# Retuned pacing between layers and in the expert loop: lagged expert-weight loads in the last layer, clock-keeping matmuls spread over the gathered rows, and a later slot for one half of an output projection

A Trainium2 kernel in raw Bass, reviewed for correctness before it was run.

## The reference

~~~python
import math
import jax, jax.numpy as jnp
from jax import lax
import numpy as np
D_MODEL = 1024
BATCH = 1
SEQ = 256
DEPTH = 2
GRID_W = 64
CTX_LEN = 256
HEAD_DIM = 64
A_HEADS = 8
A_KV_HEADS = 2
ROPE_THETA = 10000.0
Q_BLOCK = 128
B_HEADS = 4
WIN_ROWS_MAX = 8
WIN_COLS = 16
C_CH = 256
C_SHORT = 3
C_POS_BANDS = 16
C_POS_DIM = 2 * C_POS_BANDS + 1
C_FILTER_HIDDEN = 64
C_DECAY_TARGET = 1e-2
C_FAST_DECAY = 0.3
C_SLOW_DECAY = 1.5
A_W = A_HEADS * HEAD_DIM
A_KV_W = A_KV_HEADS * HEAD_DIM
B_W = B_HEADS * HEAD_DIM
MIX_W = A_W + B_W + C_CH
A_Q0 = 0
A_K0 = A_Q0 + A_W
A_V0 = A_K0 + A_KV_W
B_Q0 = A_V0 + A_KV_W
B_K0 = B_Q0 + B_W
B_V0 = B_K0 + B_W
C0 = B_V0 + B_W
PROJ_W = C0 + 3 * C_CH
N_EXPERTS = 64
TOP_K = 8
N_GROUPS = 8
TOPK_GROUPS = 4
EXPERT_HIDDEN = 128
SHARED_HIDDEN = 256
ROUTED_SCALE = 2.5
DN_ALPHA = (2 * DEPTH) ** 0.25
DN_BETA = (8 * DEPTH) ** -0.25
LN_EPS = 1e-6
RMS_EPS = 1e-6
kernel_name = "hybrid_dit_gqa_natten_hyena_moe"
F32 = jnp.float32
def layer_norm(x, g=None, b=None):
    xf = x.astype(F32)
    mu = jnp.mean(xf, -1, keepdims=True)
    var = jnp.mean(jnp.square(xf - mu), -1, keepdims=True)
    y = (xf - mu) * lax.rsqrt(var + LN_EPS)
    if g is not None:
        y = y * g.astype(F32) + b.astype(F32)
    return y.astype(x.dtype)
def rms_norm(x, g):
    xf = x.astype(F32)
    y = xf * lax.rsqrt(jnp.mean(jnp.square(xf), -1, keepdims=True) + RMS_EPS) * g.astype(F32)
    return y.astype(x.dtype)
def ada_modulation(cvec, w, b):
    m = jax.nn.silu(cvec) @ w + b
    return jnp.split(m, 6, axis=-1)
def modulate(x, shift, scale):
    return layer_norm(x) * (1 + scale) + shift
def to_heads(t, n):
    return t.reshape(t.shape[:-1] + (n, HEAD_DIM))
def axial_rope(n_tok):
    t = jnp.arange(n_tok)
    row = (t // GRID_W).astype(F32)
    col = (t % GRID_W).astype(F32)
    half = HEAD_DIM // 2
    inv = ROPE_THETA ** (-jnp.arange(0, half, 2, dtype=F32) / half)
    ang = jnp.concatenate([row[:, None] * inv, col[:, None] * inv], -1)
    return jnp.cos(ang), jnp.sin(ang)
def apply_rope(x, cos, sin):
    xf = x.astype(F32)
    x1, x2 = xf[..., 0::2], xf[..., 1::2]
    out = jnp.stack([x1 * cos - x2 * sin, x1 * sin + x2 * cos], -1).reshape(x.shape)
    return out.astype(x.dtype)
def dense_attention(q, k, v):
    bsz, lq, h, dh = q.shape
    g = k.shape[2]
    qg = q.reshape(bsz, lq, g, h // g, dh)
    s = jnp.einsum('bqgrd,bkgd->bgrqk', qg, k).astype(F32) * (dh ** -0.5)
    p = jax.nn.softmax(s, -1).astype(v.dtype)
    o = jnp.einsum('bgrqk,bkgd->bqgrd', p, v)
    return o.reshape(bsz, lq, h * dh)
def gqa_latent(q, k, v, k_ctx, v_ctx):
    bsz, n = q.shape[:2]
    nb = n // Q_BLOCK
    rep = A_HEADS // A_KV_HEADS
    kk = jnp.concatenate([k_ctx, k], 1)
    vv = jnp.concatenate([v_ctx, v], 1)
    qb = q.reshape(bsz, nb, Q_BLOCK, A_KV_HEADS, rep, HEAD_DIM).transpose(1, 0, 3, 4, 2, 5)
    scale = HEAD_DIM ** -0.5
    def block(qi):
        s = jnp.einsum('bgrqd,bkgd->bgrqk', qi, kk).astype(F32) * scale
        p = jax.nn.softmax(s, -1).astype(vv.dtype)
        return jnp.einsum('bgrqk,bkgd->bgrqd', p, vv)
    o = lax.map(block, qb)
    return o.transpose(1, 0, 4, 2, 3, 5).reshape(bsz, n, A_W)
def neighbourhood_attention(q, k, v, k_ctx, v_ctx, rpb):
    bsz, n = q.shape[:2]
    rows = n // GRID_W
    wr = min(WIN_ROWS_MAX, rows)
    grid = lambda t: t.reshape(bsz, rows, GRID_W, B_HEADS, HEAD_DIM)
    qg, kg, vg = grid(q), grid(k), grid(v)
    col = np.arange(GRID_W)
    col_start = np.clip(col - WIN_COLS // 2, 0, GRID_W - WIN_COLS)
    col_idx = col_start[:, None] + np.arange(WIN_COLS)[None, :]
    dc = col_idx - col[:, None] + WIN_COLS - 1
    scale = HEAD_DIM ** -0.5
    n_win = wr * WIN_COLS
    def row_block(r):
        rs = jnp.clip(r - wr // 2, 0, rows - wr)
        qr = lax.dynamic_index_in_dim(qg, r, axis=1, keepdims=False)
        kr = lax.dynamic_slice_in_dim(kg, rs, wr, axis=1)
        vr = lax.dynamic_slice_in_dim(vg, rs, wr, axis=1)
        kw = kr[:, :, col_idx]
        vw = vr[:, :, col_idx]
        dr = rs + jnp.arange(wr) - r + WIN_ROWS_MAX - 1
        bias = rpb[:, dr[None, :, None], dc[:, None, :]].astype(F32)
        s_win = jnp.einsum('bqhd,biqjhd->bhqij', qr, kw).astype(F32) * scale + bias[None]
        s_ctx = jnp.einsum('bqhd,bkhd->bhqk', qr, k_ctx).astype(F32) * scale
        s = jnp.concatenate([s_win.reshape(bsz, B_HEADS, GRID_W, n_win), s_ctx], -1)
        p = jax.nn.softmax(s, -1).astype(v.dtype)
        p_win = p[..., :n_win].reshape(bsz, B_HEADS, GRID_W, wr, WIN_COLS)
        p_ctx = p[..., n_win:]
        return (jnp.einsum('bhqij,biqjhd->bqhd', p_win, vw)
                + jnp.einsum('bhqk,bkhd->bqhd', p_ctx, v_ctx))
    o = lax.map(row_block, jnp.arange(rows))
    return o.transpose(1, 0, 2, 3, 4).reshape(bsz, n, B_W)
def short_conv(z, w, b):
    n = z.shape[1]
    p = C_SHORT // 2
    zp = jnp.pad(z, ((0, 0), (p, C_SHORT - 1 - p), (0, 0)))
    return sum(zp[:, i:i + n] * w[i] for i in range(C_SHORT)) + b
def implicit_filters(n, w1, b1, w2, b2, w3, freq):
    t = jnp.linspace(0.0, 1.0, n, dtype=F32)[:, None]
    w = 2 * math.pi * jnp.arange(n, dtype=F32)[:, None] / n
    f = jnp.linspace(1e-4, C_POS_BANDS - 1, C_POS_BANDS, dtype=F32)[None]
    z = jnp.concatenate([t, jnp.cos(f * w), -jnp.sin(f * w)], -1)
    h = jnp.sin(freq[0].astype(F32) * (z @ w1.astype(F32) + b1.astype(F32)))
    h = jnp.sin(freq[1].astype(F32) * (h @ w2.astype(F32) + b2.astype(F32)))
    h = h @ w3.astype(F32)
    lo = math.log(C_DECAY_TARGET) / C_SLOW_DECAY
    hi = math.log(C_DECAY_TARGET) / C_FAST_DECAY
    deltas = jnp.abs(jnp.linspace(lo, hi, C_CH, dtype=F32))
    decay = jnp.exp(-t * deltas[None])
    return h[:, :C_CH] * decay, h[:, C_CH:] * decay
def bidir_long_conv(u, hf, hb):
    n = u.shape[1]
    k = jnp.concatenate([hf, jnp.zeros((1, C_CH), F32), hb[1:][::-1]], 0)
    kf = jnp.fft.rfft(k, n=2 * n, axis=0)
    uf = jnp.fft.rfft(u.astype(F32), n=2 * n, axis=1)
    y = jnp.fft.irfft(uf * kf[None], n=2 * n, axis=1)[:, :n]
    return y.astype(u.dtype)
def hyena_mixer(z, conv_w, conv_b, f_w1, f_b1, f_w2, f_b2, f_w3, freq, skip):
    n = z.shape[1]
    z = short_conv(z, conv_w, conv_b)
    x0, x1, v = jnp.split(z, 3, axis=-1)
    hf, hb = implicit_filters(n, f_w1, f_b1, f_w2, f_b2, f_w3, freq)
    u = v * x1
    y = bidir_long_conv(u, hf, hb) + u * skip
    return y * x0
def moe_ffn(h, rw, rb, w1, w3, w2, sw1, sw3, sw2):
    t = h.shape[0]
    scores = jax.nn.sigmoid((h @ rw).astype(F32))
    sel = scores + rb.astype(F32)
    grp = sel.reshape(t, N_GROUPS, N_EXPERTS // N_GROUPS)
    gscore = lax.top_k(grp, 2)[0].sum(-1)
    _, gidx = lax.top_k(gscore, TOPK_GROUPS)
    gmask = jax.nn.one_hot(gidx, N_GROUPS, dtype=F32).sum(1) > 0
    emask = jnp.repeat(gmask, N_EXPERTS // N_GROUPS, axis=1)
    _, eidx = lax.top_k(jnp.where(emask, sel, -jnp.inf), TOP_K)
    wsel = jnp.take_along_axis(scores, eidx, -1)
    wsel = wsel / jnp.sum(wsel, -1, keepdims=True) * ROUTED_SCALE
    gate = jnp.sum(jax.nn.one_hot(eidx, N_EXPERTS, dtype=F32) * wsel[..., None], 1)
    a = jnp.einsum('td,edh->teh', h, w1)
    b = jnp.einsum('td,edh->teh', h, w3)
    act = (jax.nn.silu(a) * b * gate[..., None].astype(h.dtype))
    routed = jnp.einsum('teh,ehd->td', act, w2)
    shared = (jax.nn.silu(h @ sw1) * (h @ sw3)) @ sw2
    return (routed + shared).astype(h.dtype)
def moe_per_sample(h, rw, rb, w1, w3, w2, sw1, sw3, sw2):
    return lax.map(lambda hs: moe_ffn(hs, rw, rb, w1, w3, w2, sw1, sw3, sw2), h)
def setup_inputs(seed: int = 0) -> dict:
    key = jax.random.key(seed)
    ks = iter(jax.random.split(key, 40))
    nrm = lambda shape, s: jax.random.normal(next(ks), shape, F32) * s
    D = D_MODEL
    L = DEPTH
    return {
        "x": nrm((BATCH, SEQ, D), 1.0),
        "c": nrm((BATCH, D), 1.0),
        "ctx": nrm((BATCH, CTX_LEN, D), 1.0),
        "c_ctx": nrm((D,), 1.0),
        "ada_w": nrm((L, D, 6 * D), 0.5 * D ** -0.5),
        "ada_b": nrm((L, 6 * D), 0.02),
        "w_in": nrm((L, D, PROJ_W), D ** -0.5),
        "q_gain": 1.0 + nrm((L, HEAD_DIM), 0.05),
        "k_gain": 1.0 + nrm((L, HEAD_DIM), 0.05),
        "nat_rpb": nrm((L, B_HEADS, 2 * WIN_ROWS_MAX - 1, 2 * WIN_COLS - 1), 0.1),
        "hy_conv_w": nrm((L, C_SHORT, 3 * C_CH), 0.5),
        "hy_conv_b": nrm((L, 3 * C_CH), 0.02),
        "hy_f_w1": nrm((L, C_POS_DIM, C_FILTER_HIDDEN), C_POS_DIM ** -0.5),
        "hy_f_b1": nrm((L, C_FILTER_HIDDEN), 0.1),
        "hy_f_w2": nrm((L, C_FILTER_HIDDEN, C_FILTER_HIDDEN), C_FILTER_HIDDEN ** -0.5),
        "hy_f_b2": nrm((L, C_FILTER_HIDDEN), 0.1),
        "hy_f_w3": nrm((L, C_FILTER_HIDDEN, 2 * C_CH), 0.01),
        "hy_freq": 1.0 + nrm((L, 2, C_FILTER_HIDDEN), 0.1),
        "hy_skip": nrm((L, C_CH), 0.5),
        "w_out": nrm((L, MIX_W, D), DN_BETA * MIX_W ** -0.5),
        "ln1_g": 1.0 + nrm((L, D), 0.05),
        "ln1_b": nrm((L, D), 0.02),
        "router_w": nrm((L, D, N_EXPERTS), D ** -0.5),
        "router_b": nrm((L, N_EXPERTS), 0.01),
        "exp_w1": nrm((L, N_EXPERTS, D, EXPERT_HIDDEN), D ** -0.5),
        "exp_w3": nrm((L, N_EXPERTS, D, EXPERT_HIDDEN), D ** -0.5),
        "exp_w2": nrm((L, N_EXPERTS, EXPERT_HIDDEN, D), DN_BETA * EXPERT_HIDDEN ** -0.5),
        "sh_w1": nrm((L, D, SHARED_HIDDEN), D ** -0.5),
        "sh_w3": nrm((L, D, SHARED_HIDDEN), D ** -0.5),
        "sh_w2": nrm((L, SHARED_HIDDEN, D), DN_BETA * SHARED_HIDDEN ** -0.5),
        "ln2_g": 1.0 + nrm((L, D), 0.05),
        "ln2_b": nrm((L, D), 0.02),
    }
def reference(x, c, ctx, c_ctx, ada_w, ada_b, w_in, q_gain, k_gain, nat_rpb, hy_conv_w, hy_conv_b,
              hy_f_w1, hy_f_b1, hy_f_w2, hy_f_b2, hy_f_w3, hy_freq, hy_skip, w_out, ln1_g, ln1_b,
              router_w, router_b, exp_w1, exp_w3, exp_w2, sh_w1, sh_w3, sh_w2, ln2_g, ln2_b):
    n_lat = x.shape[1]
    cos, sin = axial_rope(n_lat)
    cos, sin = cos[:, None, :], sin[:, None, :]
    xc = ctx
    for l in range(DEPTH):
        last = l == DEPTH - 1
        sh1, sc1, g1, sh2, sc2, g2 = [m[:, None, :] for m in ada_modulation(c, ada_w[l], ada_b[l])]
        csh1, csc1, cg1, csh2, csc2, cg2 = ada_modulation(c_ctx, ada_w[l], ada_b[l])
        w = w_in[l]
        hy_args = (hy_conv_w[l], hy_conv_b[l], hy_f_w1[l], hy_f_b1[l], hy_f_w2[l], hy_f_b2[l],
                   hy_f_w3[l], hy_freq[l], hy_skip[l])
        moe_args = (router_w[l], router_b[l], exp_w1[l], exp_w3[l], exp_w2[l],
                    sh_w1[l], sh_w3[l], sh_w2[l])
        hc = modulate(xc, csh1, csc1)
        if last:
            pkv_a = hc @ w[:, A_K0:B_Q0]
            pkv_b = hc @ w[:, B_K0:C0]
        else:
            pc = hc @ w
            pkv_a = pc[..., A_K0:B_Q0]
            pkv_b = pc[..., B_K0:C0]
        kca = rms_norm(to_heads(pkv_a[..., :A_KV_W], A_KV_HEADS), k_gain[l])
        vca = to_heads(pkv_a[..., A_KV_W:], A_KV_HEADS)
        kcb = to_heads(pkv_b[..., :B_W], B_HEADS)
        vcb = to_heads(pkv_b[..., B_W:], B_HEADS)
        if not last:
            qca = rms_norm(to_heads(pc[..., A_Q0:A_K0], A_HEADS), q_gain[l])
            qcb = to_heads(pc[..., B_Q0:B_K0], B_HEADS)
            oc = jnp.concatenate([dense_attention(qca, kca, vca),
                                  dense_attention(qcb, kcb, vcb),
                                  hyena_mixer(pc[..., C0:], *hy_args)], -1)
            xc_mid = layer_norm(DN_ALPHA * xc + cg1 * (oc @ w_out[l]), ln1_g[l], ln1_b[l])
            hc2 = modulate(xc_mid, csh2, csc2)
            xc = layer_norm(DN_ALPHA * xc_mid + cg2 * moe_per_sample(hc2, *moe_args), ln2_g[l], ln2_b[l])
        hx = modulate(x, sh1, sc1)
        px = hx @ w
        qa = apply_rope(rms_norm(to_heads(px[..., A_Q0:A_K0], A_HEADS), q_gain[l]), cos, sin)
        ka = apply_rope(rms_norm(to_heads(px[..., A_K0:A_V0], A_KV_HEADS), k_gain[l]), cos, sin)
        va = to_heads(px[..., A_V0:B_Q0], A_KV_HEADS)
        qb = to_heads(px[..., B_Q0:B_K0], B_HEADS)
        kb = to_heads(px[..., B_K0:B_V0], B_HEADS)
        vb = to_heads(px[..., B_V0:C0], B_HEADS)
        ox = jnp.concatenate([gqa_latent(qa, ka, va, kca, vca),
                              neighbourhood_attention(qb, kb, vb, kcb, vcb, nat_rpb[l]),
                              hyena_mixer(px[..., C0:], *hy_args)], -1)
        x = layer_norm(DN_ALPHA * x + g1 * (ox @ w_out[l]), ln1_g[l], ln1_b[l])
        hx2 = modulate(x, sh2, sc2)
        x = layer_norm(DN_ALPHA * x + g2 * moe_per_sample(hx2, *moe_args), ln2_g[l], ln2_b[l])
    return x
_drawn_inputs = setup_inputs
def setup_inputs(seed=0):
    import zlib
    import numpy as np
    out = dict(_drawn_inputs(seed))
    spreads = {}
    factors = {'ctx': 4.282,
     'q_gain': 8.0,
     'k_gain': 8.0,
     'nat_rpb': 53.084,
     'hy_conv_b': 8.0,
     'hy_f_w1': 2.695,
     'hy_f_b1': 8.0,
     'hy_f_w2': 2.814,
     'hy_f_b2': 8.0,
     'hy_f_w3': 2.865,
     'hy_freq': 8.0}
    for name, (base, spread) in spreads.items():
        noise = np.random.default_rng([zlib.crc32(name.encode()), seed]).standard_normal(out[name].shape)
        drawn = base * np.exp(spread * noise) if base else spread * noise
        out[name] = __import__('jax').numpy.asarray(drawn.astype(out[name].dtype))
    for name, factor in factors.items():
        out[name] = (out[name] * factor).astype(out[name].dtype)
    return out
~~~

## The kernel before

This version passed the check below.

Parts that the change does not touch are left out, as marked.

~~~python
import math
from contextlib import ExitStack
import concourse.bass as bass
import numpy as np
from concourse import mybir
F32 = mybir.dt.float32
BF16 = mybir.dt.bfloat16
F32R = mybir.dt.float32r
I32 = mybir.dt.int32
U32 = mybir.dt.uint32
ALU = mybir.AluOpType
ACT = mybir.ActivationFunctionType
AX = mybir.AxisListType
P = 128
DEPTH = 2
D = 1024
KD = D // P
SEQ = 256
GRID_W = 64
HEAD = 64
A_HEADS, A_KV, B_HEADS = 8, 2, 4
A_W, A_KV_W, B_W, C_CH = 512, 128, 256, 256
# ... lines 23 to 26 left out
MIX = A_W + B_W + C_CH
EXPERTS, TOP_K, GROUPS, TOP_GROUPS, HIDDEN, SHARED = 64, 8, 8, 4, 128, 256
ROUTED_SCALE = 2.5
ALPHA = (2 * DEPTH) ** 0.25
EPS = 1e-6
BANDS = 16
POS = 2 * BANDS + 1
FHID = 64
HALF = 512
TILES = 4
STREAMS = ((0, 1), (2, 3))
FULL = ((0, 1, 2, 3), (2, 3))
QUAD = (tuple((e, slice(32 * e, 32 * e + 32)) for e in range(4)),)
PAIR = (tuple((e, slice(64 * e, 64 * e + 64)) for e in range(2)),)
QUARTERS = tuple(slice(32 * i, 32 * i + 32) for i in range(4))
FOUR_IN_THREE = (tuple(zip((0, 0, 0, 1), QUARTERS)), ((1, slice(0, 64)), (2, slice(64, 128))), tuple(zip((2, 3, 3, 3), QUARTERS)))
SINGLE = (((0, slice(0, P)),),)
DOUBLE = SINGLE * 2
# ... lines 45 to 48 left out
FORCED = ((39, 40, 41, 42), (16, 17, 18, 19))
CLASSES = (((1, QUAD), (13, PAIR), (6, FOUR_IN_THREE), (5, SINGLE), (1, DOUBLE), (1, FOUR_IN_THREE)),
           ((9, QUAD), (10, PAIR), (1, FOUR_IN_THREE), (2, PAIR)))
LAST_PAIRS = (3, 0)
PAIRS = 1
UNITS = tuple(sum(n * len(shape) for n, shape in classes) for classes in CLASSES)
SHARE = 32
UNROLL = 4
RING = 3
MASKED = -1e30
ROTATING = 6
EXTRA_TURNS = 2
EXTRA_UNITS = (24, 20)
EXTRA = tuple(EXTRA_TURNS * n for n in EXTRA_UNITS)
AHEAD = 3
BLOCKS = tuple(n + m + UNROLL for n, m in zip(UNITS, EXTRA))
BLOCKS_MAX = max(BLOCKS)
LISTED = tuple(EXPERTS + n + UNROLL for n in EXTRA)
LISTED_MAX = max(LISTED)
EMPTY = 8192
LAST_RANKS = float(1 << 17)
# ... lines 70 to 92 left out
    many[PAIRS] -= LAST_PAIRS[l]
    many = [n - front.count(i) for i, n in enumerate(many)]
    every, mixed = sum(many), []
    for n in range(every):
        late = [((n + 1) * k / every - mixed.count(i), i) for i, k in enumerate(many)]
        mixed.append(max(late)[1])
    seq, x = [], 0
    for i in front + mixed + [PAIRS] * LAST_PAIRS[l]:
        shape = classes[i][1]
        for unit in shape:
            seq.append((column[i], [(x + e, where[i] + e, r) for e, r in unit]))
            column[i] += 1
        x += experts_of(shape)
        where[i] += experts_of(shape)
    assert len(seq) == UNITS[l] and x == EXPERTS
    return seq
SEQUENCE = [sequence(l) for l in range(DEPTH)]
RING_X = (9, 10)
W2_LAG = 2
UNLAGGED = 8
COUNT_AT = 6
QA_SLOT, CP_SLOT, ROWS_SLOT = 7, 8, 9
GATES_EARLY = 4
GATES_FROM = 20
GATES_OUT, GATES_BACK = 37, 39
SUM_ORDER = (2, 3, 0, 1)
TILE_JOBS = (("hT1", 2), ("q", 2), ("kv", 2), ("hT1", 3), ("q", 3), ("hT1", 0), ("kv", 3), ("hT1", 1), ("kv", 0), ("kv", 1))
CLOCK_ROWS = (30, 14, 5)
FOLD = 32
STORES = 3
LAYER_ITEMS = 8
FIRST_PART = 6
PARTS, LAST_PARTS = (3, 6, 7), (6, 8)
TABLES = 3
EARLY = 3
def column_of(l, n):
    return SEQUENCE[l][n][0] if n < len(SEQUENCE[l]) else n
CONST = {}
_at = 0
for _n, _w in (("ident", P), ("cos", 2 * 32), ("sin", 2 * 32), ("iota", SEQ), ("iota_expert", 1), ("key_row", DEPTH * EXPERTS), ("key", DEPTH),
               ("starts", DEPTH * (EXPERTS + 1)),
               ("before8", 64), ("high", TILES), ("low", TOP_K), ("plus", 3), ("pick", 8)):
    CONST[_n] = (_at, _at + _w)
    _at += _w
CONST_W = _at
ONCE = {}
_at = 0
# ... lines 140 to 142 left out
ONCE_W = _at
# ... lines 144 to 220 left out
            keys = (0, 1) if t < 2 else (0, 1, 2, 3)
            mine += [(t, "A", h, keys) for h in (0, 4, 1, 5, 2, 6, 3, 7)]
            mine += [(t, "B", h, keys) for h in range(B_HEADS)]
        units.append(mine)
    return units
ADA_GROUPS = 3
ADA_RING = 4
ADA_Q, ADA_KV = (2, 2, 2, 2), (2, 2, 2, 2)
ADA_JOBS = (4, 9, 10, 12, 13, 14, 15, 17, 18, 20, 21, 23)
ADA_FRONT = ADA_GROUPS * KD
COLUMNS_AT = 13
ADA_BEFORE_WO = 3
T_LAG, PV_LAG = 1, 2
CHAIN_STEPS = 10
PER_TILE = (A_HEADS + B_HEADS) // 2
WO_AFTER = (2, 4)
def tile_at(i, after):
    g, rest = divmod(i - after, PER_TILE)
    return g - 1 if rest == 0 and g >= 1 else None
def plan():
    jobs, units = Banks(), attention_units()
    for name in ("fil1", "fil2"):
        for l in range(DEPTH):
            jobs.add((name, l), "vector")
    def filters(t):
        if t == 0:
            for l in range(DEPTH):
                for tt in (0, 1):
                    jobs.add(("fil3", l, tt), "vector")
        elif t <= DEPTH:
            for m in (0, 1):
                for cs in (0, 1):
                    jobs.add(("filK", t - 1, m, cs), "vector")
    for l in range(DEPTH):
        full = FULL[l]
        for v in () if l else (0, 1):
            for kk in range(2 if v else 4):
                jobs.add(("hT", l, 1, v, kk), ("scalar", "vector")[kk % 2])
        if l:
# ... lines 260 to 282 left out
            for cs in (0, 1):
                jobs.add(("U", l, m, cs), "vector")
        n = len(units[l]) // 2
        for i in range(n + PV_LAG):
            if i < n:
                for u in (2 * i, 2 * i + 1):
                    jobs.add(("S", l, u), "scalar")
            if l == 0 and i in ADA_JOBS:
                jobs.add(("ada", ADA_JOBS.index(i)), "vector")
            if l == 0 and i == COLUMNS_AT:
                jobs.add(("columns", 1), "scalar")
            if i == 0:
                jobs.add(("bqk", l, 3), "scalar")
                for ct in (0, 1):
                    jobs.add(("yh", l, ct), "vector")
            if 0 <= i - T_LAG < n:
                for u in (2 * (i - T_LAG), 2 * (i - T_LAG) + 1):
                    jobs.add(("PT", l, u), "scalar")
            for h in (0, 1):
                g = tile_at(i, WO_AFTER[h])
                if g is not None and g < len(full) - 1:
                    jobs.add(("wo", l, full[g], h), "vector")
        for h in (0, 1):
            jobs.add(("wo", l, full[-1], h), "vector")
        for t in full[:-1]:
            for h in (0, 1):
                jobs.add(("hT", l, 2, t, h), "scalar")
        if l == DEPTH - 1:
            jobs.add(("sh", l, full[0]), "vector")
        for h in (0, 1):
            jobs.add(("hT", l, 2, full[-1], h), "scalar")
        if l < DEPTH - 1:
            jobs.add(("sh", l, full[1]), "scalar")
        jobs.add(("count", l), "vector")
        if l == DEPTH - 1:
            jobs.add(("sh", l, full[1]), "vector")
        jobs.add(("ends", l), "vector")
        jobs.add(("list", l), "vector")
        jobs.add(("over", l), "vector")
# ... lines 322 to 350 left out
def hybrid_backbone(nc, a, out, scratch):
# ... lines 352 to 356 left out
    with ExitStack() as ctx:
        def sb(name, cols, dt=F32, rows=P):
            return ctx.enter_context(nc.sbuf_tensor(name, [rows, cols], dt))
        def sem(name):
            return ctx.enter_context(nc.semaphore(name))
        X = sb("residual", TILES * D)[:, :].rearrange("p (t d) -> p t d", t=TILES)
        HN = sb("tokens_h", TILES * D)[:, :].rearrange("p (t d) -> p t d", t=TILES)
        HT = sb("features_h", KD * HALF)[:, :].rearrange("p (k t) -> p k t", k=KD)
        QKV = sb("qkv", TILES * D)[:, :].rearrange("p (t d) -> p t d", t=TILES)
        BQK_ = sb("b_qk", 4 * HALF)
        CP_ = sb("c_padded", 6 * 2 * (SEQ + 2))
        QA_ = sb("a_q", 4 * HALF)
        KA0 = sb("a_k", HALF)
        MODS = sb("shift_scale_gate_norm", 8 * D)
        MODA = MODS[:, 0:4 * D].rearrange("p (w v d) -> p w v d", w=2, v=2)
        MODG = MODS[:, 4 * D:6 * D].rearrange("p (v d) -> p v d", v=2)
        LNB = MODS[:, 6 * D:8 * D].rearrange("p (w d) -> p w d", w=2)
        ADAW = MODS[:, :].rearrange("p (s j c) -> p s j c", s=ADA_RING, j=4)
        MODC = sb("mod_columns", DEPTH * 4 * KD)[:, :].rearrange("p (l w v k) -> p l w v k", l=DEPTH, w=2, v=2)
        WB = sb("weights", RING * 4096)
        KF = sb("filters", DEPTH * 4 * C_CH)[:, :].rearrange("p (l m s c) -> p l m s c", l=DEPTH, m=2, s=2)
        TAB = sb("tab", CONST_W)
        GAIN = sb("gains", DEPTH * 2 * HEAD)[:, :].rearrange("p (l w d) -> p l w d", l=DEPTH, w=2)
        HYC = sb("hyena_columns", DEPTH * 26)[:, :].rearrange("p (l c) -> p l c", l=DEPTH)
        MP = sb("mod_rows_and_probs", 4 * HALF)
        MROW = MP[:, 0:2 * HALF].rearrange("p (s c) -> p s c", s=2)
        RW = sb("router_w", KD * EXPERTS)[:, :].rearrange("p (k e) -> p k e", k=KD)
        RB = sb("router_b", DEPTH * EXPERTS)[:, :].rearrange("p (l e) -> p l e", l=DEPTH)
        PB = MP[:, 2 * HALF:4 * HALF].rearrange("p (s c) -> p s c", s=2)
        PT = sb("probs_T", 2 * HALF)[:, :].rearrange("p (s c) -> p s c", s=2)
        TRI = sb("count_tables", ONCE_W, BF16)
        SIL = sb("silu_a", HIDDEN)
        ACTV = sb("expert_act", HIDDEN)
        ACTT = sb("expert_act_T", P)
        CS = sb("cond", KD * 2)[:, :].rearrange("p (k v) -> p k v", k=KD)
        STAT = sb("stats", TILES * 12)[:, :].rearrange("p (t c) -> p t c", t=TILES)
        MV = sb("mean_var", TILES * 2)[:, :].rearrange("p (t c) -> p t c", t=TILES)
        RS = sb("rstd", 40, I32)
        NV = sb("newton_v", 40)
        NT = sb("newton_t", 40)
        SS = sb("square_sums", 40)
        NM = sb("neg_max", 4)
        SM = sb("prob_sum", 4)
        RC = sb("prob_recip", 4)
# ... lines 401 to 403 left out
        PSB = sb("slot_and_block", 4 * TILES * 8, I32)[:, :].rearrange("p (w c) -> p w c", w=4)
        TOKEN = sb("token_of_slot", BLOCKS_MAX, I32)
        CHOICE = sb("choice_of_slot", BLOCKS_MAX + 1, I32)
        IDXB = sb("gather_index", UNROLL, I32)
        IDYB = sb("scatter_index", UNROLL, I32)
        LIST = sb("block_experts", LISTED_MAX + 1, I32, rows=1)
        NB1 = sb("block_counts", 20)
        SHARES = sb("shares", P, BF16, rows=EXPERTS)
        TOKF = sb("token_of_slot_f", BLOCKS[-1])
        GATE = sb("gate_of_slot", BLOCKS[-1])
        BQK = BQK_[:, :].rearrange("p (f t) -> p f t", f=4)
        CP = CP_[:, :].rearrange("p (f s t) -> p f s t", f=6, s=2)
        QA = QA_[:, :].rearrange("p (c t) -> p c t", c=4)
        OT = HT
        QN = HN[:, 0:3, :].rearrange("p t d -> p (t d)")[:, 0:4 * 640].rearrange("p (t h d) -> p t h d", t=4, h=10)
        MASK_SB = HN[:, 2, 512:1024].rearrange("p (t c) -> p t c", t=2)
        SQ = HN[:, 3, 0:640].rearrange("p (h d) -> p h d", h=10)
        RP = PT.rearrange("p s c -> p (s c)")[:, 0:640].rearrange("p (w h d) -> p w h d", w=2, h=10)
        P_ = (PB[:, 0, :], PB[:, 1, :], HN[:, 3, 0:HALF], HN[:, 3, HALF:D])
        P_T = (PT[:, 0, :], PT[:, 1, :], CP_[:, 0:HALF], CP_[:, HALF:D])
        MACC = QKV
        SW13 = QKV.rearrange("p t d -> p (t d)").rearrange("p (m k c) -> p m k c", m=2, k=KD)
        SW2 = QA_[:, :].rearrange("p (c n) -> p c n", c=2)
        UT = CP_[:, 0:4 * C_CH].rearrange("p (t c) -> p t c", t=4)
        YF = CP_[:, 4 * C_CH:4 * C_CH + 4 * HALF].rearrange("p (m s c) -> p m s c", m=2, s=2)
        XG = MODA.rearrange("p w v d -> p (w v) d")
        XGT = BQK_[:, :].rearrange("p (s k t) -> p s k t", s=2, k=KD)
        YSB = HN
        Y_REST = X[:, 0:2, :]
        Y_HIGH = [HN[:, s_, :].bitcast(BF16)[:, 1:2 * D:2] for s_ in (0, 1)]
        Y_MID = [X[:, s_, :].bitcast(BF16)[:, 1:2 * D:2] for s_ in (0, 1)]
        Y_LOW = [HN[:, 2 + s_, :].bitcast(BF16)[:, 0:D] for s_ in (0, 1)]
        RT = CP_[:, 0:12 * 256].rearrange("p (a c) -> p a c", a=12)
        SG = PB.rearrange("p s c -> p (s c)")[:, 0:2 * SHARED].rearrange("p (s c) -> p s c", s=2)
        SAW = MROW.rearrange("p s c -> p (s c)").rearrange("p (t c) -> p t c", t=TILES)
        GROW = KA0[:, :].bitcast(BF16)[:, 0:HALF].rearrange("p (s t) -> p s t", s=2)
        ST = PT.rearrange("p s c -> p (s c)")[:, 0:8 * P].rearrange("p (s h t) -> p s h t", s=4, h=2)
        ONE_S = [HN[:, s_, :].bitcast(BF16)[:, 0:TOP_K * P].rearrange("p (j c) -> p j c", j=TOP_K) for s_ in (0, 1)]
        ONE_B = [[HN[:, s_, :].bitcast(BF16)[:, TOP_K * P:TOP_K * (P + n)].rearrange("p (j c) -> p j c", j=TOP_K) for s_ in (0, 1)] for n in BLOCKS]
        ONE_X = [[HN[:, 2 + s_, :].bitcast(BF16)[:, 0:2 * TOP_K * n].rearrange("p (j w c) -> p j w c", j=TOP_K, w=2)
                  for s_ in (0, 1)] for n in BLOCKS]
        ONE_G = [X[:, g_, :].bitcast(BF16)[:, 0:3 * TOP_K * BLOCKS[1]].rearrange("p (j w c) -> p j w c", j=TOP_K, w=3)
                 for g_ in (0, 1)]
        YG = [x.rearrange("p (k d) -> p k d", k=2) for x in (
            QA_[:, :], BQK_[:, :], WB[:, 0:2 * D], WB[:, 2 * D:4 * D],
            MODS[:, 0:2 * D], MODS[:, 2 * D:4 * D], CP_[:, 0:2 * D], MP[:, :])]
        GATE_SPREAD = PT.rearrange("p s c -> p (s c)").rearrange("p (r m) -> p r m", m=FOLD)
        GATE_ROWS, FOLD_SB = KA0[0:FOLD, 0:P], KA0[:, P:P + 2 * FOLD]
        SCORES, PLACES = (KA0[:, o:o + 256] for o in (0, 256))
        SPARE = CP_[:, 9 * 256:9 * 256 + BLOCKS_MAX]
        ONCE_SB = QA_[:, D:D + ONCE_W]
        CSP = [m[:, :].rearrange("p (k v) -> p k v", k=KD // 2) for m in (SIL, ACTT)]
        WOT = KF[:, 0].rearrange("p m s c -> p (m s c)").rearrange("p (s c) -> p s c", s=2)
        ADAB = RW.rearrange("p k e -> p (k e)")
        DECAY = QA_[:, 0:D].rearrange("p (t c) -> p t c", t=2)
        FW3 = BQK_[0:FHID, 0:D].rearrange("p (l c) -> p l c", l=DEPTH)
        POS_SB = BQK_[0:POS, D:D + SEQ]
        FW1 = BQK_[0:POS, 1280:1280 + DEPTH * FHID].rearrange("p (l c) -> p l c", l=DEPTH)
        FW2 = BQK_[0:FHID, 1408:1408 + DEPTH * FHID].rearrange("p (l c) -> p l c", l=DEPTH)
        FCOL = BQK_[0:FHID, 1536:1536 + DEPTH * 4].rearrange("p (l c) -> p l c", l=DEPTH)
        DFT0 = PB.rearrange("p s c -> p (s c)")
        FILT = [CP_[:, 0:3 * D], WB[:, 2 * 4096:2 * 4096 + 3 * D]]
        FH = [m[:, 0:D].rearrange("p (n c) -> p n c", n=4) for m in FILT]
        FT = [m[:, D:2 * D].rearrange("p (t c) -> p t c", t=2) for m in FILT]
        FS = [m[:, 2 * D:3 * D].rearrange("p (t c) -> p t c", t=2) for m in FILT]
# ... lines 469 to 511 left out
        PS = [ctx.enter_context(nc.psum_tensor(f"bank{i}", [P, HALF], F32)) for i in range(8)]
        O_BANK = PS[6:8]
        XT_PS = PS[0:2]
        AB_PS = (PS[2], PS[6])
        AT_PS = (PS[3][:, 0:P], PS[6][:, 2 * P:3 * P])
        Y_PS = (PS[4:6], (PS[7], PS[7]))
        ACC = [PS[2:4], PS[4:6]]
        def bank(name):
            return PS[jobs.of[name][0] % ROTATING]
        SUM = (tuple(O_BANK), tuple(bank(("hT1", 1, SUM_ORDER[1], h)) for h in (0, 1)), tuple(O_BANK), tuple(O_BANK))
# ... lines 522 to 578 left out
        idx_ready = sem("token_list_ready")
        gathered = [sem(f"choices_gathered{i}") for i in range(2)]
        gates_turned = sem("gates_of_rows_ready")
        choice_used = sem("choices_added")
# ... lines 583 to 601 left out
        def _(sp):
# ... lines 603 to 655 left out
            def rows_back(g):
                if g >= 2:
                    sp.wait_ge(choice_used, g - 1)
                for strip in range(4):
                    load(YG[g % 2 * 4 + strip], y_rows[SUM_ORDER[g], strip], gathered[g % 2])
            at = 0
            for l in range(DEPTH):
# ... lines 663 to 701 left out
                L = loop[l]
                sp.wait_ge(bank_filled, jobs.filled(("wo", l, TILES - 1, 1)))
                every, ring_n, loads, fixed = len(SEQUENCE[l]), RING_X[l], EXPERTS, len(FORCED[l])
                where = {x: w for _, experts in SEQUENCE[l] for x, w, _ in experts}
                user = {x: n for n, (_, experts) in enumerate(SEQUENCE[l]) for x, _, _ in experts}
                def send_w13(slot, e):
                    for m, name in ((0, "exp_w1"), (1, "exp_w3")):
                        load(expert_w13(slot)[:, m], a[name][l][e].rearrange("a (p k) h -> (a p) k h", k=KD), L[f"w13_in{slot}"])
                def send_w2(slot, e):
                    load(expert_w2(slot), a["exp_w2"][l][e].rearrange("a h d -> (a h) d"), L[f"w2_in{slot}"])
                def listed(n):
                    return bass.ds(sp.value_load(LIST[0:1, bass.ds(n, 1)], min_val=0, max_val=EXPERTS - 1), 1)
                def load_w13(slot, n, gone=None):
                    e = listed(n)
                    if gone is not None:
                        sp.wait_ge(L["ab_ps"], gone)
                    send_w13(slot, e)
                def load_w2(slot, n, gone=None):
                    e = listed(n)
                    if gone is not None:
                        sp.wait_ge(L["y_ps"], gone)
                    send_w2(slot, e)
                for x in range(fixed):
                    e = FORCED[l][where[x] + fixed - EXPERTS]
                    send_w13(x, slice(e, e + 1))
                    send_w2(x, slice(e, e + 1))
                sp.wait_ge(list_ready, 2 * l + 1)
                end = loads - UNLAGGED
                for x in range(fixed, end + W2_LAG):
                    if x < end:
                        if x == UNROLL:
                            sp.wait_ge(bank_filled, jobs.filled(("sh", l, FULL[l][-1])))
                        elif x == QA_SLOT:
                            sp.wait_ge(shared_added if l == DEPTH - 1 else sh_ps, 1 if l == DEPTH - 1 else 4)
                        elif x == CP_SLOT:
                            sp.wait_ge(idx_ready, l + 1)
                        elif x == ROWS_SLOT and x < ring_n:
                            sp.wait_ge(onehot_g, 1)
                        load_w13(x % ring_n, where[x], user[x - ring_n] + 1 if x >= ring_n else None)
                    y = x - W2_LAG
                    if y >= fixed:
                        load_w2(y % ring_n, where[y], 2 * user[y - ring_n] + 2 if y >= ring_n else None)
                for _, experts in SEQUENCE[l]:
                    mine = [x for x, _, _ in experts if x >= end]
                    for x in mine:
                        load_w13(x % ring_n, where[x], user[x - ring_n] + 1)
                    for x in mine:
                        load_w2(x % ring_n, where[x], 2 * user[x - ring_n] + 2)
                if l < DEPTH - 1:
                    over = max(user[max(x for x in range(loads) if x % ring_n == slot)] for slot in (1, 2, 3))
                    sp.wait_ge(L["ab_ps"], over + 1)
                    sp.wait_ge(L["y_ps"], 2 * over + 2)
                    for _ in range(2):
                        ring_load(at)
                        at += 1
                sp.wait_ge(list_ready, 2 * l + 2)
                more = sp.value_load(LIST[0:1, LISTED[l]:LISTED[l] + 1], min_val=0, max_val=EXTRA[l])
                each = EXTRA_UNITS[l]
                with sp.Fori(0, EXTRA_TURNS) as i:
                    with sp.If(i * each < more):
                        for u in range(each):
                            gone = every + max(0, u + 1 - UNROLL)
                            load_w13(UNROLL + u % UNROLL, i * each + (loads + u), i * each + gone)
                            load_w2(UNROLL + u % UNROLL, i * each + (loads + u), i * (2 * each) + 2 * gone)
                sp.wait_ge(L["ab_ps"], more + every)
                sp.wait_ge(L["y_ps"], more * 2 + 2 * every)
# ... lines 768 to 773 left out
        def _(pe):
            waited = {"scalar": by_scalar, "vector": by_vector}
            def start(name):
                was = jobs.before(name)
                if was:
                    pe.wait_ge(waited[was[0]], was[1])
                return bank(name)
            def read_out(name):
                _, who, n = jobs.of[name]
                pe.wait_ge(waited[who], n)
            def keep_clock(b, many):
                for _ in range(many):
                    pe.matmul(b[:, 0:2 * P], ident, TAB[:, 0:2 * P], start=True, stop=True)
# ... lines 787 to 874 left out
            def sum_rows(g):
                pe.wait_ge(gathered[g % 2], 4 * 16 * (g // 2 + 1))
                if g == 0:
                    pe.wait_ge(spread_ready, 1)
                elif g >= 2:
                    pe.wait_ge(sum_read, 2 * g - 2 if g == 2 else 2 * g)
                for h in (0, 1):
                    for k in (0, 1):
                        for strip in range(4):
                            mm = pe.matmul(SUM[g][h][FOLD * strip:FOLD * strip + FOLD, :],
                                           GATE_SPREAD[:, 8 * SUM_ORDER[g] + 2 * strip + k, :],
                                           YG[g % 2 * 4 + strip][:, k, h * HALF:(h + 1) * HALF], start=k == 0, stop=k == 1)
                mm.then_inc(choice_used, 1)
            def tile_T(t, n):
                pe.wait_ge(h_ready, n)
                for h in (0, 1):
                    b = start(("hT1", 1, t, h))
                    for k in range(4):
                        mm = pe.transpose(b[:, k * P:(k + 1) * P], HN[:, t, 4 * h + k:D:KD], ident)
                    mm.then_inc(bank_filled, 1)
            def keys_values(l, t, w):
                b = start(("kv", l, t))
                for k in range(KD):
                    mm = pe.matmul(b[:, :], HT[:, k, t * P:(t + 1) * P], w[:, k, :], start=k == 0, stop=k == KD - 1)
                mm.then_inc(bank_filled, 1)
            h_count = 0
            for l in range(DEPTH):
                full = FULL[l]
                if l:
                    gates_to_rows()
                    for g in (0, 1):
                        keep_clock(bank(("q", 1, full[0])), CLOCK_ROWS[g])
                        sum_rows(g)
                    keep_clock(bank(("q", 1, full[0])), CLOCK_ROWS[2])
                if l == 0:
                    pe.wait_ge(consts_in, 3 * 16)
                    pe.wait_ge(filt_in, 5 * 16)
                    filter_layer(0, 0)
                    filter_layer(1, 0)
                    pe.wait_ge(silu_c, 2)
                    ada(0, 0)
                    ada(0, 1)
                    filter_layer(0, 1)
                    filter_layer(1, 1)
                    ada(0, 2)
                    ada(0, 3)
                    ada(0, 4)
                def queries(t, halves=False):
                    w = arrived(("win", l, 0)).rearrange("p (k c) -> p k c", k=KD)
                    b = start(("q", l, t))
                    for k in range(KD):
                        if halves and k % 4 == 0:
                            read_out(("hT1", l, t, k // 4))
# ... lines 928 to 1058 left out
                def transposed(i):
                    for u in (2 * i, 2 * i + 1):
                        U = unit_base[l] + u
# ... lines 1062 to 1066 left out
                def product(i):
                    t, kind, _, keys = mine[2 * i]
                    read_out(("PT", l, 2 * i + 1))
                    N = pair_base[l] + i
# ... lines 1071 to 1080 left out
                def project(g, h):
                    t = full[g]
                    pe.wait_ge(o_read, pair_base[l] + PER_TILE * (g + 1))
                    if g == 0:
                        read_out(("yh", l, 1))
# ... lines 1086 to 1090 left out
                    mm.then_inc(bank_filled, 1)
                for i in range(n + PV_LAG):
                    if i < n:
                        scores(i)
                    if i == 0:
                        queries_keys(3)
                        long_conv()
                        read_out(("bqk", l, 3))
                    if l == 0 and i == PV_LAG:
                        pe.wait_ge(ada_read, ADA_GROUPS)
                    if l == 0 and i in ADA_JOBS:
                        ada_job(ADA_JOBS.index(i))
                    if l == 0 and i == COLUMNS_AT:
                        columns(1)
                    if 0 <= i - PV_LAG < n:
                        product(i - PV_LAG)
                    if 0 <= i - T_LAG < n:
                        transposed(i - T_LAG)
                    for h in (0, 1):
                        g = tile_at(i, WO_AFTER[h])
                        if g is not None and g < len(full) - 1:
                            project(g, h)
                project(len(full) - 1, 0)
                project(len(full) - 1, 1)
                def route(g):
                    t = full[g]
                    read_out(("hT", l, 2, t, 1))
                    if g == 0:
                        pe.wait_ge(router_in, 16 * (l + 1))
                    for k in range(KD):
                        mm = pe.matmul(O_BANK[1][:, g * EXPERTS:(g + 1) * EXPERTS], HT[:, k, t * P:(t + 1) * P], RW[:, k, :],
                                       start=k == 0, stop=k == KD - 1)
                    if t == full[-1]:
                        mm.then_inc(logits, 1)
                def shared_part(b, t, ks):
                    for k in ks:
                        mm = pe.matmul(b[:, :].rearrange("p (m c) -> p m c", m=2), HT[:, k, t * P:(t + 1) * P],
                                       SW13[:, :, k, :], start=k == 0, stop=k == KD - 1)
                    return mm
# ... lines 1130 to 1226 left out
                for g in range(len(full)):
                    N_ = g + l * len(FULL[0])
# ... lines 1229 to 1253 left out
                L = loop[l]
                ab, at, yp, ring_n, every = AB_PS[l], AT_PS[l], Y_PS[l], RING_X[l], len(SEQUENCE[l])
                summed = l == DEPTH - 1
                pe.wait_ge(idx_ready, l + 1)
                pe.wait_ge(tables_ready, TABLES)
                def tokens_T(u, first=False):
# ... lines 1260 to 1265 left out
                    mm.then_inc(L["xT_ps"], 1)
                def products(u, experts):
                    for slot, fills, _ in experts:
                        pe.wait_ge(L[f"w13_in{slot}"], fills * 32)
                    pe.wait_ge(L["xT_scalar"], u.n(1))
                    pe.wait_ge(L["xT_vector"], u.n(1))
                    for k in range(KD):
                        for slot, _, r in experts:
                            mm = pe.matmul(ab[r, 0:2 * HIDDEN].rearrange("p (m h) -> p m h", m=2),
                                           XGT[:, u.slot() % 2, k, r], expert_w13(slot)[:, :, k, :],
                                           start=k == 0, stop=k == KD - 1)
                    mm.then_inc(L["ab_ps"], 1)
                def act_T(u):
                    pe.wait_ge(L["act"], u.n(1))
                    pe.transpose(at, ACTV[:, :], ident).then_inc(L["actT_ps"], 1)
                def second(u, experts, h, first=False):
                    if h == 0:
                        pe.wait_ge(L["actT"], u.n(1))
                        for slot, fills, _ in experts:
                            pe.wait_ge(L[f"w2_in{slot}"], fills * 16)
                    if summed and h == 1:
                        pe.wait_ge(L["y_scalar"], u.n(1))
                    elif not first:
                        pe.wait_ge(L["y_scalar" if h == 0 and not summed else "y_vector"], u.n())
                    for slot, _, r in experts:
                        mm = pe.matmul(yp[h][r, :], ACTT[:, r], expert_w2(slot)[:, h * HALF:(h + 1) * HALF],
                                       start=True, stop=True)
# ... lines 1293 to 1304 left out
                if summed:
# ... lines 1306 to 1310 left out
                    mm.then_inc(onehot_used, 1)
                places = [[(x % ring_n, x // ring_n + 1, r) for x, _, r in listed] for _, listed in SEQUENCE[l]]
                final = every - 1
                for n in range(every):
                    u, experts = At(0, n), places[n]
                    if n == COUNT_AT:
                        pe.wait_ge(list_ready, 2 * l + 2)
                        more = pe.value_load(LIST[0:1, LISTED[l]:LISTED[l] + 1], min_val=0, max_val=EXTRA[l])
                    if not (summed and n == final):
                        products(u, experts)
                    if n and summed:
                        combine(At(0, n - 1), 0)
# ... lines 1323 to 1327 left out
                    if summed and n == final - 1:
                        products(At(0, final), places[final])
                    second(u, experts, 0, first=n == 0)
                    if n and summed:
                        combine(At(0, n - 1), 1)
                    if summed:
                        second(u, experts, 1)
                if summed:
                    combine(At(0, final), 0)
# ... lines 1337 to 1368 left out
        def _(act):
            done = [0]
            steps = [0]
            def filled(name):
                act.wait_ge(bank_filled, jobs.filled(name))
                return bank(name)
            def drained(name, ins):
                done[0] += 1
# ... lines 1377 to 1386 left out
            def ada(n):
# ... lines 1388 to 1390 left out
                G = n % ADA_GROUPS
# ... lines 1392 to 1407 left out
            for l in range(DEPTH):
# ... lines 1409 to 1484 left out
                def exponent(u):
                    nk = len(mine[u][3]) * P
                    U = unit_base[l] + u
# ... lines 1488 to 1496 left out
                for i in range(n + PV_LAG):
                    if i < n:
                        exponent(2 * i)
                    if 0 <= i - PV_LAG < n:
                        u = 2 * (i - PV_LAG)
                        t, kind, h, _ = mine[u]
                        N = pair_base[l] + i - PV_LAG
# ... lines 1504 to 1570 left out
                L = loop[l]
                ab, at, yp, every = AB_PS[l], AT_PS[l], Y_PS[l], len(SEQUENCE[l])
                summed = l == DEPTH - 1
                act.wait_ge(h_stored, stored(l, len(full)))
# ... lines 1575 to 1623 left out
        def _(dve):
# ... lines 1625 to 1633 left out
            def filled(name):
                dve.wait_ge(bank_filled, jobs.filled(name))
                return bank(name)
            def drained(name, ins):
                done[0] += 1
# ... lines 1639 to 1733 left out
            for l in range(DEPTH):
# ... lines 1735 to 1899 left out
                for i in range(n + PV_LAG):
                    pair = (2 * i, 2 * i + 1) if i < n else ()
                    for u in pair:
                        t, kind, h, keys = mine[u]
                        nk = len(keys) * P
                        U = unit_base[l] + u
# ... lines 1906 to 1913 left out
                    for u in pair:
                        U = unit_base[l] + u
# ... lines 1916 to 1918 left out
                        dve.reciprocal(RC[:, U % 4:U % 4 + 1], SM[:, U % 4:U % 4 + 1]).then_inc(sums_inverted, 1)
                    if l == 0 and i in ADA_JOBS:
                        m = ADA_JOBS.index(i)
                        G, slot = m // 4, (m // 4 + 1) % 2
                        b = filled(("ada", m))
                        if m in (0, 4):
                            dve.wait_ge(row_sent[slot], 32)
                        if m == 8:
                            dve.wait_ge(bank_filled, jobs.filled(("columns", 1)))
                        if m % 4 == 0:
                            drained(("ada", m), ts(MROW[:, slot, :], b[:, :], const("plus")[:, G:G + 1], None, ALU.add))
                        else:
                            drained(("ada", m), tt(MROW[:, slot, :], MROW[:, slot, :], b[:, :], ALU.add))
                        if m % 4 == 3:
                            dve.nop().then_inc(ada_read, 1)
                    if i == 0:
                        long_conv()
                    for _ in range(CHAIN_STEPS - CHAIN_STEPS // 2):
                        next(chain, None)
                    g = tile_at(i, WO_AFTER[0])
                    if g is not None and g < len(full) - 1:
                        for _ in chain:
                            pass
                        chain, begun = iter(()), mixed(g)
                        next(begun)
                    g = tile_at(i, WO_AFTER[1])
                    if g is not None and g < len(full) - 1:
                        chain = begun
                        next(chain)
                dve.nop().then_inc(bias_used, 1)
                for _ in chain:
                    pass
                for _ in mixed(len(full) - 1):
                    pass
                dve.wait_ge(h_ready, TILES + l * (TILES + len(FULL[0])) + len(full))
                dve.nop().then_inc(rows_used, 1)
                W_ = EXPERTS * len(full)
                nt = len(full)
                def R(i, w=W_):
                    return {0: SCORES, 5: PLACES}.get(i, RT[:, i, :])[:, 0:w]
                def R3(i):
                    return R(i).rearrange("p (t e) -> p t e", t=nt)
                def shared_act(g, t):
                    n_ = len(FULL[0]) * l + g
                    b = filled(("sh", l, t))
# ... lines 1964 to 1972 left out
                G = nt * GROUPS
# ... lines 1974 to 2039 left out
                NB16 = RT[:, 11, :].bitcast(BF16)
                count, key, rank, base, end, over, upto, t1, t2 = (NB1[0:EXPERTS, i:i + 1] for i in range(9))
                b = filled(("count", l))
                iota = const("iota")[0:EXPERTS, 0:EXPERTS]
# ... lines 2044 to 2052 left out
                free(stt(RT[0:EXPERTS, 7, 192:192 + EXPERTS], iota, rank, starts[:, 0:EXPERTS], ALU.is_equal, ALU.mult, accum_out=base))
                free(stt(RT[0:EXPERTS, 7, 128:128 + EXPERTS], iota, rank, starts[:, 1:EXPERTS + 1], ALU.is_equal, ALU.mult, accum_out=end))
                dve.wait_ge(vector_step, steps[0])
                link(stt(t2, end, -float(SHARE), count, ALU.mult, ALU.add))
                link(stt(t2, base, float(SHARE), t2, ALU.mult, ALU.add))
                link(ts(over, t2, 0.5, None, ALU.is_gt))
# ... lines 2059 to 2064 left out
                free(ts(NB16[0:EXPERTS, 192:256], ident[0:EXPERTS, 0:EXPERTS], base, None, ALU.mult))
                free(ts(NB16[0:EXPERTS, 256:320], ident[0:EXPERTS, 0:EXPERTS], end, None, ALU.mult))
                if l == DEPTH - 1:
                    shared_act(1, full[1])
# ... lines 2069 to 2133 left out
                L = loop[l]
                ab, at, yp, every = AB_PS[l], AT_PS[l], Y_PS[l], len(SEQUENCE[l])
                summed = l == DEPTH - 1
                if summed:
# ... lines 2138 to 2325 left out
        def _(pool):
# ... lines 2327 to 2356 left out
            for l in range(DEPTH):
# ... lines 2358 to 2396 left out
                for g in range(nt):
# ... lines 2398 to 2401 left out
                    N_ = g + l * len(FULL[0])
# ... lines 2403 to 2406 left out
                L = loop[l]
# ... lines 2408 to 2411 left out
                pool.wait_ge(h_stored, stored(l, nt))
                scatters, every = l < DEPTH - 1, len(SEQUENCE[l])
                def gather(u, column, copies):
                    v = u.slot()
# ... lines 2416 to 2471 left out
def kernel(**inputs):
# ... lines 2473 to 2475 left out
    L = DEPTH
# ... lines 2477 to 2497 left out
    for n, v in arrays.items():
        v = np.ascontiguousarray(v)
        feed[f"in_{n}"] = v
        aps[n] = nc.dram_tensor(f"in_{n}", v.shape, mybir.dt.from_np(v.dtype), kind="ExternalInput").ap()
    out = nc.dram_tensor("out_latent", (SEQ, D), F32, kind="ExternalOutput").ap()
    scratch = (nc.dram_tensor("scratch_h", (TILES * P, D), F32).ap(),
               nc.dram_tensor("scratch_y", (TILES * P * TOP_K, D), F32).ap(),
               nc.dram_tensor("scratch_mod", (DEPTH, 2, 6 * D), F32).ap())
# ... lines 2506 to 2509 left out
~~~

## The change

The change removes idle time from three places. In the last layer, expert weights stream with the two-expert lag all the way to the end, instead of switching to per-unit order for the last eight. Between the layers, the dummy matmuls that keep the TensorEngine clock up are split into short bursts released as each gathered strip lands. The second half of the next-to-last tile's output projection moves one attention step later, in the plan and on both engines that follow it.

~~~diff
--- before.py
+++ after.py
@@ -108,17 +108,18 @@
     return seq
 SEQUENCE = [sequence(l) for l in range(DEPTH)]
 RING_X = (9, 10)
 W2_LAG = 2
-UNLAGGED = 8
+UNLAGGED = (8, 0)
 COUNT_AT = 6
 QA_SLOT, CP_SLOT, ROWS_SLOT = 7, 8, 9
 GATES_EARLY = 4
 GATES_FROM = 20
 GATES_OUT, GATES_BACK = 37, 39
 SUM_ORDER = (2, 3, 0, 1)
 TILE_JOBS = (("hT1", 2), ("q", 2), ("kv", 2), ("hT1", 3), ("q", 3), ("hT1", 0), ("kv", 3), ("hT1", 1), ("kv", 0), ("kv", 1))
-CLOCK_ROWS = (30, 14, 5)
+CLOCK_ROWS = ((16, 5, 5, 5), (3, 4, 4, 4))
+CLOCK_LAST = 5
 FOLD = 32
 STORES = 3
 LAYER_ITEMS = 8
 FIRST_PART = 6
@@ -236,8 +237,12 @@
 WO_AFTER = (2, 4)
 def tile_at(i, after):
     g, rest = divmod(i - after, PER_TILE)
     return g - 1 if rest == 0 and g >= 1 else None
+def due(i, h, pairs):
+    if (i, h) == (pairs - 2, 1):
+        return None
+    return pairs // PER_TILE - 2 if (i, h) == (pairs - 1, 1) else tile_at(i, WO_AFTER[h])
 def plan():
     jobs, units = Banks(), attention_units()
     for name in ("fil1", "fil2"):
         for l in range(DEPTH):
@@ -298,9 +303,9 @@
             if 0 <= i - T_LAG < n:
                 for u in (2 * (i - T_LAG), 2 * (i - T_LAG) + 1):
                     jobs.add(("PT", l, u), "scalar")
             for h in (0, 1):
-                g = tile_at(i, WO_AFTER[h])
+                g = due(i, h, n)
                 if g is not None and g < len(full) - 1:
                     jobs.add(("wo", l, full[g], h), "vector")
         for h in (0, 1):
             jobs.add(("wo", l, full[-1], h), "vector")
@@ -725,9 +730,9 @@
                     e = FORCED[l][where[x] + fixed - EXPERTS]
                     send_w13(x, slice(e, e + 1))
                     send_w2(x, slice(e, e + 1))
                 sp.wait_ge(list_ready, 2 * l + 1)
-                end = loads - UNLAGGED
+                end = loads - UNLAGGED[l]
                 for x in range(fixed, end + W2_LAG):
                     if x < end:
                         if x == UNROLL:
                             sp.wait_ge(bank_filled, jobs.filled(("sh", l, FULL[l][-1])))
@@ -740,9 +745,9 @@
                         load_w13(x % ring_n, where[x], user[x - ring_n] + 1 if x >= ring_n else None)
                     y = x - W2_LAG
                     if y >= fixed:
                         load_w2(y % ring_n, where[y], 2 * user[y - ring_n] + 2 if y >= ring_n else None)
-                for _, experts in SEQUENCE[l]:
+                for _, experts in SEQUENCE[l] if UNLAGGED[l] else ():
                     mine = [x for x, _, _ in experts if x >= end]
                     for x in mine:
                         load_w13(x % ring_n, where[x], user[x - ring_n] + 1)
                     for x in mine:
@@ -902,11 +907,14 @@
                 full = FULL[l]
                 if l:
                     gates_to_rows()
                     for g in (0, 1):
-                        keep_clock(bank(("q", 1, full[0])), CLOCK_ROWS[g])
+                        for strip in range(4):
+                            if strip:
+                                pe.wait_ge(gathered[g], 16 * strip)
+                            keep_clock(bank(("q", 1, full[0])), CLOCK_ROWS[g][strip])
                         sum_rows(g)
-                    keep_clock(bank(("q", 1, full[0])), CLOCK_ROWS[2])
+                    keep_clock(bank(("q", 1, full[0])), CLOCK_LAST)
                 if l == 0:
                     pe.wait_ge(consts_in, 3 * 16)
                     pe.wait_ge(filt_in, 5 * 16)
                     filter_layer(0, 0)
@@ -1106,9 +1114,9 @@
                         product(i - PV_LAG)
                     if 0 <= i - T_LAG < n:
                         transposed(i - T_LAG)
                     for h in (0, 1):
-                        g = tile_at(i, WO_AFTER[h])
+                        g = due(i, h, n)
                         if g is not None and g < len(full) - 1:
                             project(g, h)
                 project(len(full) - 1, 0)
                 project(len(full) - 1, 1)
@@ -1934,15 +1942,15 @@
                     if i == 0:
                         long_conv()
                     for _ in range(CHAIN_STEPS - CHAIN_STEPS // 2):
                         next(chain, None)
-                    g = tile_at(i, WO_AFTER[0])
+                    g = due(i, 0, n)
                     if g is not None and g < len(full) - 1:
                         for _ in chain:
                             pass
                         chain, begun = iter(()), mixed(g)
                         next(begun)
-                    g = tile_at(i, WO_AFTER[1])
+                    g = due(i, 1, n)
                     if g is not None and g < len(full) - 1:
                         chain = begun
                         next(chain)
                 dve.nop().then_inc(bias_used, 1)
~~~

## The check

The check is the build for the chip, then a run in the instruction-level simulator with its race detector on. The run must end, and the outputs must be finite and agree with the reference within bounds. The ways it can end:

A. it passes
B. a data race: two accesses to the same memory (SBUF, PSUM or DRAM) that nothing orders, a PSUM bank conflict among them
C. a semaphore race: a wait that different increments can meet, or an increment or clear that is not ordered with a wait and can change what the wait sees
D. deadlock or hang: instructions wait on each other for ever, whether the build finds the cycle, the simulator stops, or the run times out
E. NaN or inf turns up in an output or on the way
F. wrong values: finite, but they differ from the reference by more than the check allows
G. a read of memory that was never written or still holds another tile's data, or an access out of bounds
H. the build refuses the kernel: no space, an operand or instruction that the hardware rules do not allow, or a check of the builder such as low-precision accumulation
I. the chip stops the program with an error

## The review, before the run

**Clock bursts and `gathered` (highest risk).** `rows_back(g)` issues four loads, `load(YG[g % 2 * 4 + strip], ..., gathered[g % 2])`. For g = 0 and 1 nothing waits between them, so up to four DMAs are in flight on one semaphore, for a total of 64.

The old code waited only for the full count, `pe.wait_ge(gathered[g % 2], 4 * 16 * (g // 2 + 1))`. Refill g=2 was held by `sp.wait_ge(choice_used, g - 1)`, so each of those waits had exactly one set of increments that could meet it.

The new code adds `pe.wait_ge(gathered[g], 16 * strip)`, which waits for 16, 32 and 48 of 64. The Trainium skill's DMA page says completion is not FIFO per issuing engine. It also says that two DMAs in flight on one semaphore can fill each other's counts. Any of the four loads, or a mixture of their per-engine increments, can therefore meet the wait for 16.

No data depends on these partial waits: `sum_rows` still waits for 64 before it reads YG. The values are safe, but the wait itself is ambiguous, and a race detector that judges semaphores need not know that it only paces. The rest of the kernel avoids this form: `w13_in{slot}` and `w2_in{slot}` are per slot, and both wait for whole fills.

If the detector treats DMAs of one SP queue as ordered, these waits are clean. Nothing shown establishes that.

**Hang at the same place.** The waits for 16, 32 and 48 stand just before an existing wait for 64 on the same semaphore, with only matmuls between. They add no dependency.

**PSUM of the bursts.** `keep_clock` writes the same `bank(("q", 1, full[0]))` as before. The counts become 31 and 15, then 5. Its bank differs from O_BANK and from the `hT1` tile 3 banks in SUM. Safe.

**`UNLAGGED = (8, 0)`.** For l=1, `end` is 64 and x runs from 4 to 65. The last w13 load is x=63, and w2 loads y=62 and 63 at x=64 and 65, so every expert is loaded once.
- While SP waits for `user[x-10]+1`, w13 is issued through x-1 and w2 through x-3.
- A unit spans at most four experts, so PE needs w13 to at most x-7 and w2 no further than that.
- The w2 wait on `user[x-12]` needs at most the following unit's w13 as well, about x-5. There is no cycle.
- Slot reuse keeps the same `ab_ps` and `y_ps` guards. The extra turns still wait for at least `every`.
- The conditional iterable in the `for` is valid Python.

**`due`.** PER_TILE is 6, with 24 pairs in layer 0 and 12 in layer 1.
- Layer 0: (22,1) gives None and (23,1) gives 24//6-2 = 2. Layer 1: (10,1) gives None and (11,1) gives 0. Each projection half still occurs once.
- Plan order at i=23 is S, S, ada 11, PT, PT, wo. PE does scores, `ada_job`, product, transposed, project. DVE drains ada 11 and then advances `begun`. All three agree.
- `begun` exists from i=20 or i=8, and `chain` is empty meanwhile.

**Bank rotation after the move.** Taking the plan as round robin over six banks, in layer 0 wo(2,1) follows PT43, the next PTs follow S46 and S47, wo(3,0) follows ada 11, and a later hT follows wo(2,1). Every predecessor drains without needing its successor. Layer 1 works out the same way. The job total is unchanged, so later jobs keep their banks.

**Other buffers.** The mixing chain starts later, so it comes no closer to the mask in HN[:,2]. Remaining steps are drained after the loop.

**Shapes, dtypes, numerics, uninitialised reads.** No operand, formula or accumulation order changes.

The place that deserves the least trust is `pe.wait_ge(gathered[g], 16 * strip)`.

Chances: A 0.36, B 0.03, C 0.54, D 0.03, E 0.005, F 0.015, G 0.005, H 0.01, I 0.005.

Forecast: C

## The result

The version failed with a semaphore race.

~~~text
SemaphoreRace: PE (I-10618) waits for semaphore $164 choices_gathered0 >= 16, which can be met by SP (I-3066) (incremented it to 16) and also by SP (I-3069) (incremented it to 64): on hardware the wait may pass after either.
~~~

## The repair

A later version passed the same check. Against the failing version:

~~~diff
--- before.py
+++ after.py
@@ -111,20 +111,19 @@
 W2_LAG = 2
 UNLAGGED = (8, 0)
 COUNT_AT = 6
 QA_SLOT, CP_SLOT, ROWS_SLOT = 7, 8, 9
 GATES_EARLY = 4
 GATES_FROM = 20
 GATES_OUT, GATES_BACK = 37, 39
 SUM_ORDER = (2, 3, 0, 1)
 TILE_JOBS = (("hT1", 2), ("q", 2), ("kv", 2), ("hT1", 3), ("q", 3), ("hT1", 0), ("kv", 3), ("hT1", 1), ("kv", 0), ("kv", 1))
-CLOCK_ROWS = ((16, 5, 5, 5), (3, 4, 4, 4))
-CLOCK_LAST = 5
+CLOCK_ROWS = (37, 14, 5)
 FOLD = 32
 STORES = 3
 LAYER_ITEMS = 8
 FIRST_PART = 6
 PARTS, LAST_PARTS = (3, 6, 7), (6, 8)
 TABLES = 3
 EARLY = 3
 def column_of(l, n):
     return SEQUENCE[l][n][0] if n < len(SEQUENCE[l]) else n
@@ -902,24 +901,21 @@
                 for k in range(KD):
                     mm = pe.matmul(b[:, :], HT[:, k, t * P:(t + 1) * P], w[:, k, :], start=k == 0, stop=k == KD - 1)
                 mm.then_inc(bank_filled, 1)
             h_count = 0
             for l in range(DEPTH):
                 full = FULL[l]
                 if l:
                     gates_to_rows()
                     for g in (0, 1):
-                        for strip in range(4):
-                            if strip:
-                                pe.wait_ge(gathered[g], 16 * strip)
-                            keep_clock(bank(("q", 1, full[0])), CLOCK_ROWS[g][strip])
+                        keep_clock(bank(("q", 1, full[0])), CLOCK_ROWS[g])
                         sum_rows(g)
-                    keep_clock(bank(("q", 1, full[0])), CLOCK_LAST)
+                    keep_clock(bank(("q", 1, full[0])), CLOCK_ROWS[2])
                 if l == 0:
                     pe.wait_ge(consts_in, 3 * 16)
                     pe.wait_ge(filt_in, 5 * 16)
                     filter_layer(0, 0)
                     filter_layer(1, 0)
                     pe.wait_ge(silu_c, 2)
                     ada(0, 0)
                     ada(0, 1)
                     filter_layer(0, 1)
~~~

## Why

**The fault.** The changed TensorEngine code puts partial waits before each of the first two sums:

`if strip:`
`pe.wait_ge(gathered[g], 16 * strip)`

For g = 0 and g = 1 these are waits for 16, 32 and 48. The semaphore is fed by `rows_back(g)`, which issues four loads in a row:

`load(YG[g % 2 * 4 + strip], y_rows[SUM_ORDER[g], strip], gathered[g % 2])`

Each load adds 16, so a group brings the semaphore to 64. This agrees with the full wait in `sum_rows`, `4 * 16 * (g // 2 + 1)`, which is 64 for g = 0 and 1. The only wait inside `rows_back` is `sp.wait_ge(choice_used, g - 1)`, under `if g >= 2`. For g = 0 no load waits for another, so all four can be in flight together.

**How the message comes about.** The semaphore `choices_gathered0` is `gathered[0]`, and 16 is the threshold at strip 1 of g = 0. The message names two increments by SP. I-3066 brought the count to 16 and I-3069 brought it to 64, so in this run they were the first and last of four steps of 16.

Those values are only the order of this run. The message takes neither increment as ordered before the other: it names both as able to meet the wait. On a chip, a mixture of the loads' per-engine increments can meet the wait for 16. The wait therefore has more than one possible source, which is what the detector reports.

The waits for 32 and 48, and all three on `gathered[1]`, have the same form. The message shows only the first.

**Why the old form passed.** A wait for 64 needs all four loads, whatever their order. The refill for g = 2 goes to the same semaphore, but SP first waits for `choice_used` to reach 1. In the code shown, PE raises `choice_used` once per `sum_rows`, and the raise to 1 comes in `sum_rows(0)`, after the wait for 64. No increment of the second fill can therefore meet the first fill's wait.

**The repair.** Deleting the strip loop with its `pe.wait_ge(gathered[g], 16 * strip)` removes the fault. What remains is one burst, `keep_clock(bank(("q", 1, full[0])), CLOCK_ROWS[g])`, followed by the full wait in `sum_rows`. This is a cure and not a silencing, because no partial wait on that semaphore is left for `gathered[0]` or `gathered[1]`. It also gives up the pacing by arrival.

The return to a flat `CLOCK_ROWS` and the loss of `CLOCK_LAST` follow from deleting the loop. The values 37, 14 and 5 only set how many dummy matmuls run. They replace 31, 15 and 5 in the failing version and have no part in the race.

The repaired version keeps `UNLAGGED = (8, 0)`, and its diff does not touch `due` or its uses. That version passed, so neither of those parts breaks the check.

**Not settled.** Pacing by strip could keep its form with one semaphore for each of the eight `YG` buffers, if the kernel can first free enough semaphores for the six more that this takes, each waited for at its full 16 per fill and with `sum_rows` waiting for all four of its group. Not run.

## On a chip

The ambiguity is real on a chip, but it should do no harm to values: the Trainium skill's page "DMA: Bandwidth & Descriptors" says several DMAs in flight on one semaphore can fill each other's counts and that an intermediate count does not tell which bytes have landed. By the code, only dummy matmuls stand between the partial waits and the wait in `sum_rows`, and `sum_rows` still waits for the full 64 before it reads `YG`, so only the timing of the bursts could shift; no chip run is shown.

## The review in hindsight

The review forecast the right letter and named the right line. The deciding step was to count the producers of the semaphore: "Any of the four loads, or a mixture of their per-engine increments, can therefore meet the wait for 16." It reached this from `rows_back`, where nothing waits between the loads for g = 0 and 1.

It also separated the two questions correctly. The values are safe because the wait for 64 stands before the reads, yet the partial wait is ambiguous to a detector that judges semaphores.

It left open whether the detector would treat loads of one SP queue as ordered, and kept 0.36 on a pass. The run closed this point: two increments by SP were reported as alternatives.

Its clearances of `UNLAGGED` and `due` agree with the passing version, which keeps both.

## What to carry to other kernels

When a change adds a wait below the full count on a semaphore, list every increment that can be in flight at that moment. If several DMAs on the semaphore can be in flight together, no count short of the sum of all of them is a definite event, even when one engine issued them in order. This holds for waits that guard no data as well: the detector here refused a wait that only paced dummy matmuls. When a single wait for the full count is split into steps, check each step on its own.
